# A change to a kernel

A Trainium2 kernel in Tile for eight cores. Each change is traced through the code before it is run; then its result is given, and at the end why.

## The inputs

From the reference program:

~~~python
D_MODEL = 1024
BATCH = 1
SEQ = 256
DEPTH = 1
GDN_HEADS = 8
GDN_DK = 128
GDN_DV = 128
GDN_CONV = 4
GDN_CHUNK = 64
NSA_HEADS = 8
NSA_GROUPS = 2
NSA_DH = 128
CMP_BLOCK = 32
CMP_STRIDE = 16
CMP_HIDDEN = 256
SEL_BLOCK = 64
SEL_TOPN = 16
WINDOW = 512
NSA_Q_BLOCK = 32
FORCE_BONUS = 1000.0
REL_BUCKETS = 32
REL_MAX_DIST = 1024
FFN_HIDDEN = ((8 * D_MODEL + 3 * 256 - 1) // (3 * 256)) * 256
NORM_EPS = 1e-6
GDN_QK_W = GDN_HEADS * GDN_DK
GDN_V_W = GDN_HEADS * GDN_DV
NSA_W = NSA_HEADS * NSA_DH
NSA_KV_W = NSA_GROUPS * NSA_DH
IN_SPLITS = (GDN_QK_W, GDN_QK_W, GDN_V_W, GDN_V_W, GDN_HEADS, GDN_HEADS,
             NSA_W, 6 * NSA_KV_W, 3 * NSA_HEADS, 2 * D_MODEL)
IN_WIDTH = sum(IN_SPLITS)
kernel_name = "hybrid_gdn_nsa_gated_merge_swiglu"
_drawn_inputs = setup_float32
def setup_float32(seed: int = 0) -> dict:
    key = jax.random.key(0)
    ks = jax.random.split(key, 21)
    L = DEPTH
    f32 = jnp.float32
    def nrm(k, shape, scale):
        return jax.random.normal(k, shape, f32) * scale
    dt = jnp.exp(jax.random.uniform(ks[5], (L, GDN_HEADS), f32, math.log(1e-3), math.log(1e-1)))
    return {
        "x": nrm(ks[0], (BATCH, SEQ, D_MODEL), 1.0),
        "norm1_w": 1.0 + nrm(ks[1], (L, D_MODEL), 0.02),
        "w_in": nrm(ks[2], (L, D_MODEL, IN_WIDTH), D_MODEL ** -0.5),
        "conv_w": nrm(ks[3], (L, GDN_CONV, 2 * GDN_QK_W + GDN_V_W), GDN_CONV ** -0.5),
        "a_log": jnp.log(jax.random.uniform(ks[4], (L, GDN_HEADS), f32, 1.0, 16.0)),
        "dt_bias": dt + jnp.log(-jnp.expm1(-dt)),
        "gdn_norm_w": 1.0 + nrm(ks[6], (L, GDN_DV), 0.02),
        "cmp_pe": nrm(ks[7], (L, 2, CMP_BLOCK, NSA_DH), 0.02),
        "cmp_w1": nrm(ks[8], (L, 2, CMP_BLOCK * NSA_DH, CMP_HIDDEN), (CMP_BLOCK * NSA_DH) ** -0.5),
        "cmp_w2": nrm(ks[9], (L, 2, CMP_HIDDEN, NSA_DH), CMP_HIDDEN ** -0.5),
        "q_norm_w": 1.0 + nrm(ks[10], (L, NSA_DH), 0.02),
        "k_norm_w": 1.0 + nrm(ks[11], (L, 3, NSA_DH), 0.02),
        "rel_bias": nrm(ks[12], (REL_BUCKETS, NSA_HEADS), 0.5),
        "w_proj_a": nrm(ks[13], (L, GDN_V_W, D_MODEL), GDN_V_W ** -0.5),
        "w_proj_b": nrm(ks[14], (L, NSA_W, D_MODEL), NSA_W ** -0.5),
        "w_out": nrm(ks[15], (L, D_MODEL, D_MODEL), D_MODEL ** -0.5),
        "norm2_w": 1.0 + nrm(ks[16], (L, D_MODEL), 0.02),
        "w_gate": nrm(ks[17], (L, D_MODEL, FFN_HIDDEN), D_MODEL ** -0.5),
        "w_up": nrm(ks[18], (L, D_MODEL, FFN_HIDDEN), D_MODEL ** -0.5),
        "w_down": nrm(ks[19], (L, FFN_HIDDEN, D_MODEL), FFN_HIDDEN ** -0.5),
    }
def setup_float32(seed=0):
    import zlib
    import numpy as np
    out = dict(_drawn_inputs(seed))
    spreads = {}
    factors = {'norm1_w': 4.28,
     'gdn_norm_w': 8.0,
     'cmp_pe': 43.521,
     'q_norm_w': 8.0,
     'k_norm_w': 8.0,
     'norm2_w': 13.517,
     'rel_bias': 4.98}
    for name, (base, spread) in spreads.items():
        noise = np.random.default_rng([zlib.crc32(name.encode()), seed]).standard_normal(out[name].shape)
        drawn = base * np.exp(spread * noise) if base else spread * noise
        out[name] = jnp.asarray(drawn.astype(out[name].dtype))
    for name, factor in factors.items():
        out[name] = (out[name] * factor).astype(out[name].dtype)
    return out
def setup_inputs():
    return {k: jnp.asarray(v).astype(jnp.bfloat16) for k, v in setup_float32(0).items()}
~~~

## The kernel

This version passes the check below. Parts that the changes do not touch are left out, as marked.

~~~python
import numpy as np
import ml_dtypes
import concourse.bass as bass
import concourse.tile as tile
from concourse import mybir
AF = mybir.ActivationFunctionType
OP = mybir.AluOpType
AX = mybir.AxisListType
F32 = mybir.dt.float32
BF = mybir.dt.bfloat16
NEG = -1e30
EPS = 1e-6
# ... lines 13 to 30 left out
class _InOrder:
    def __init__(self, tc, eng):
        self._tc, self._eng = tc, eng
    def __getattr__(self, name):
# ... lines 35 to 37 left out
        def call(*a, **k):
            r = f(*a, **k)
            if r is not None and hasattr(r, "ins"):
# ... lines 41 to 43 left out
def _consts():
    i = np.arange(128)
    ident = np.eye(128)
    anti = np.eye(128)[::-1]
    upper = (i[:, None] <= i[None]).astype(np.float64)
    mask_lo = np.where(i[:, None] > i[None], 0.0, NEG)
    mask_up = np.where(i[:, None] <= i[None], 0.0, NEG)
    def blk(n):
        return (i[:, None] // n) == (i[None] // n)
    m8 = blk(8)
    m32 = blk(32) & ~blk(8)
    m128 = ~blk(32)
# ... lines 56 to 62 stand in the diff
    oh = (np.arange(32)[:, None] == buck[None]) & (dist >= 0)[None]
    gm = np.where(dist >= 0, 0.0, NEG)[None]
    return [a.astype(np.float32).astype(ml_dtypes.bfloat16) for a in (ident, big, np.concatenate([oh, gm], 0))]
def kernel(tc, ins, outs):
    nc = tc.nc
    V, S, T, G, SY = (_InOrder(tc, e) for e in (nc.vector, nc.scalar, nc.tensor, nc.gpsimd, nc.sync))
# ... lines 69 to 72 left out
    with (
        tc.sbuf_pool(name="sb", bufs=1) as sb,
        tc.sbuf_pool(name="wk", bufs=2) as wk,
        tc.psum_pool(name="ps", bufs=1) as ps,
    ):
        def t_(shape, dt, name):
            return sb.tile(shape, dt, name=name)
        def pg(name, dt=F32, n=512):
            return ps.tile([128, n], dt, name=name, tag="g", bufs=4)
        def pn(name, dt=F32, n=512):
            return ps.tile([128, n], dt, name=name, tag="n", bufs=4)
        def exchange(name, dst, src, mode="repeat", pattern="R p f -> S p R f", sizes=None):
            with tc.collective(replica_groups=GROUPS, shared_outs=[dst], sems=1, stream=name) as cc:
                (recv,) = cc.sems
                inc = cc.remote_dma_broadcast_einops(dst, src, remote_sem=recv, sizes=sizes, **{mode: pattern})
                cc.wait_inc(recv, inc, acquire=[dst])
        def exchange2(name, pairs, pattern, sizes):
            dsts = [d for d, _ in pairs]
            with tc.collective(replica_groups=GROUPS, shared_outs=dsts, sems=1, stream=name) as cc:
                (recv,) = cc.sems
                inc = sum(cc.remote_dma_broadcast_einops(d, p, remote_sem=recv, sizes=sizes, repeat=pattern) for d, p in pairs)
                cc.wait_inc(recv, inc, acquire=dsts)
        AGP = ("repeat", "R (q k) f -> S (R q) k f", {"k": 8})
        w_in = ins["w_in"]
        ident = t_([128, 128], BF, "ident")
# ... lines 98 to 103 left out
        wq_ = t_([128, 8, 128], BF, "wq_")
        wv_ = t_([128, 8, 128], BF, "wv_")
        wab = t_([128, 8, 48], BF, "wab")
        cb = t_([128, 898], BF, "cb")
        vc_ = t_([4, 3, 128], BF, "vc_")
# ... lines 109 to 114 stand in the diff
        gdram = nc.dram_tensor("gdram", [1, 512], BF)
        grow = t_([1, 512], BF, "grow")
        c1src = ins["cmp_w1"][0, 0].rearrange("(r p) c -> p r c", p=128)
        def wload(tile_ap, off, n=128):
            SY.dma_start(out=tile_ap, in_=w_in[0, :, bass.ds(off, n)].rearrange("(k p) c -> p k c", p=128))
        SY.dma_start(out=ident[:], in_=id_d[:])
        S.dma_start(out=x[0][:], in_=ins["x"][0, 0:128, :])
        S.dma_start(out=x[1][:], in_=ins["x"][0, 128:256, :])
        SY.dma_start(out=va[:], in_=ins["norm1_w"][:, :].rearrange("o (k p) -> (o k) p", p=128))
        S.preload_act_table_set("natural_log_exp_and_others")
        spid = nc.sync.partition_id()
        G.dma_start(out=hp2[:, 0:1], in_=ins["a_log"][:, :].to_broadcast([128, 1]))
        G.dma_start(out=hp2[:, 1:2], in_=ins["dt_bias"][:, :].to_broadcast([128, 1]))
        wload(wk_[:], spid * 128 + 1024)
        SY.dma_start(
            out=vc_[:],
            in_=ins["conv_w"][0].rearrange("t (s c) -> t s c", s=3)[:, :, bass.ds(spid * 128, 128)],
        )
        SY.dma_start(out=wab[:, :, 0:24], in_=w_in[0, :, 4096:4120].rearrange("(k p) c -> p k c", p=128))
        SY.dma_start(out=wab[:, :, 24:48], in_=w_in[0, :, 6672:6696].rearrange("(k p) c -> p k c", p=128))
        wload(wq_[:], spid * 128)
        SY.dma_start(out=relb[0:32, :], in_=ins["rel_bias"][:, :])
        SY.dma_start(out=ohs[:], in_=oh_d[:])
        SY.dma_start(out=cb[:], in_=big_d[:])
        wload(wv_[:], spid * 128 + 2048)
        koff = (spid % 4) // 2 * 512 + (spid // 4) * 128 + (5136 + 512)
        wload(wkv[:, :, 0, :], koff)
        wload(wkv[:, :, 1, :], koff + 256)
        SY.dma_start(out=vb[5:21, :], in_=ins["cmp_pe"][0, 0])
        SY.dma_start(out=vb[0:1, :], in_=ins["gdn_norm_w"][:, :])
        SY.dma_start(out=vb[1:2, :], in_=ins["norm2_w"][:, :])
        SY.dma_start(out=vb[2:3, :], in_=ins["q_norm_w"][:, :])
# ... lines 147 to 157 stand in the diff
        V.memset(ones32[:], 1.0)
        ones1 = t_([128, 1], BF, "ones1")
        V.memset(ones1[:], 1.0)
        mhalf = t_([128, 8], F32, "mhalf")
        V.memset(mhalf[:], -0.5)
        vpid = nc.vector.partition_id()
        gpid = nc.gpsimd.partition_id()
        G.dma_start(out=vb[4:5, :], in_=ins["k_norm_w"][0, bass.ds((gpid % 4) // 2 + 1, 1), :])
        pads = []
        for nm_ in "kqv":
            pad = t_([128, 260], BF, "pad" + nm_)
            V.memset(pad[:, 0:3], 0.0)
            pads.append(pad)
        V.memset(relb[32:33, :], 1.0)
        id32 = t_([128, 128], F32, "id32")
        V.tensor_copy(id32[:], ident[:])
# ... lines 174 to 180 stand in the diff
        def rsqrt(out_ap, in_ap, n):
            G.tensor_tensor(out=out_ap, in0=in_ap, in1=mhalf[0:in_ap.shape[0], 0:n], op=OP.pow)
        def warm(n):
            wp = pg("warm")
            for _ in range(n):
                T.matmul(wp[:], lhsT=wz[:, 0:128], rhs=wz[:], start=True, stop=True)
        warm(6)
        vat = pn("vat", BF, 1024)
        T.transpose(vat[:, 0:8], va[:], ident[0:8, 0:8])
# ... lines 190 to 194 left out
        S.activation(junk0[:], x[0][:], AF.Square, accum_out=ssx[:, 0:1])
        S.activation(junk1[:], x[1][:], AF.Square, accum_out=ssx[:, 1:2])
        hT = t_([128, 8, 256], BF, "hT")
        xps = [pn("xp", BF, 1024) for _ in range(3)]
        slot = {0: (0, 0), 1: (0, 1), 2: (0, 2), 3: (0, 3), 4: (1, 0), 5: (1, 1), 6: (1, 2), 7: (2, 0)}
# ... lines 200 to 209 left out
        rstd = t_([128, 2], F32, "rstd")
        vx = t_([128, 2], F32, "vx")
        V.tensor_scalar(vx[:], ssx[:], 1.0 / 1024, EPS, OP.mult, OP.add)
        rsqrt(rstd[:], vx[:], 2)
        cwT = t_([128, 12], F32, "cwT")
        V.tensor_copy(cwT[:], vct[:, 0:12])
        for k in (4, 5, 6):
            S.activation(hT[:, k, :], xsl(k), AF.Copy, scale=n1T[:, k:k + 1])
        for k in (0, 1, 2, 3):
            V.tensor_scalar(hT[:, k, :], xsl(k), n1T[:, k:k + 1], None, OP.mult)
        drs = t_([128, 2, 128], F32, "drs")
        for a in range(2):
            V.tensor_scalar(drs[:, a, :], id32[:], rstd[:, a:a + 1], None, OP.mult)
        V.tensor_scalar(hT[:, 7, :], xsl(7), n1T[:, 7:8], None, OP.mult)
        cdg = t_([128, 12, 128], BF, "cdg")
        for r in range(4, 8):
            S.activation(cdg[:, r, :], ident[:], AF.Copy, scale=cwT[:, r:r + 1])
        for r in range(0, 4):
            G.tensor_scalar(cdg[:, r, :], ident[:], cwT[:, r:r + 1], None, OP.mult)
        up32 = t_([128, 128], F32, "up32")
# ... lines 230 to 235 stand in the diff
        def proj(w, part=None, pp=None):
            pp = pn("pp") if pp is None else pp
            ks = korder if part is None else korder[4 * part:4 * part + 4]
# ... lines 239 to 245 stand in the diff
            for k in range(8):
# ... lines 247 to 253 stand in the diff
        V.tensor_scalar(za[:], abf[:, :, bass.ds(vpid, 1)].rearrange("p a o -> p (a o)"), hp2[:, 1:2], None, OP.add)
        nab = t_([128, 2], F32, "nab")
        V.scalar_tensor_tensor(nab[:], za[:], -1.0, za[:], OP.mult, OP.min)
        rbc = t_([128, 256], F32, "rbc")
        V.tensor_copy(rbc[:], rbp[:, 0:256])
        V.tensor_tensor(pads[0][:, 3:259], ppk, rbc[:], OP.mult)
        nega = t_([128, 1], F32, "nega")
        S.activation(nega[:], hp2[:, 0:1], AF.Exp)
        ez = t_([128, 2], F32, "ez")
        S.activation(ez[:], nab[:], AF.Exp)
        lz = t_([128, 2], F32, "lz")
        S.activation(lz[:], ez[:], AF.Ln, bias=1.0)
        S.preload_act_table_set("exp_and_others")
        kqT = t_([128, 2, 256], BF, "kqT")
        v2T = t_([128, 256], BF, "v2T")
        def conv(pad, tap0):
            cp = pg("cp")
            for i in range(4):
                T.matmul(cp[:, 0:256], lhsT=cdg[:, tap0 + i, :], rhs=pad[:, i:i + 256], start=(i == 0), stop=(i == 3))
            return cp[:, 0:256]
        def silu2(cp, out_ap, nm):
            th = wk.tile([128, 256], F32, name="th" + nm, tag="th", bufs=3)
            S.activation(th[:], cp, AF.Tanh, scale=0.5)
            V.scalar_tensor_tensor(out_ap, th[:], 1.0, cp, OP.add, OP.mult)
        cpk = conv(pads[0], 4)
        sp = t_([128, 2], F32, "sp")
        V.scalar_tensor_tensor(sp[:], za[:], 0.0, lz[:], OP.max, OP.add)
        gd = t_([128, 2], F32, "gd")
        V.tensor_scalar(gd[:], sp[:], nega[:, 0:1], -1.0, OP.mult, OP.mult)
# ... lines 283 to 288 stand in the diff
        T.matmul(rowp[:, 258:260], lhsT=ones32[:], rhs=gd[:], start=True, stop=True)
        V.tensor_tensor(pads[1][:, 3:259], ppq, rbc[:], OP.mult)
        gsel = t_([128, 2, 4], F32, "gsel")
        V.tensor_copy(gsel[:, :, 0:1], abf[:, :, bass.ds(vpid + 8, 1)])
        V.tensor_copy(gsel[:, :, 1:4], abf[:, :, bass.ds(vpid * 3 + 24, 3)])
        silu2(cpk, kqT[:, 0, :], "k")
        cpq = conv(pads[1], 0)
        kkp = pn("kkp")
        kkv = kkp[:].rearrange("p (s c i) -> p c s i", c=2, s=2)
        for c in range(2):
            T.matmul(kkv[:, c, 0, :], lhsT=kqT[:, 0, c * 128:(c + 1) * 128], rhs=kqT[:, 0, c * 128:(c + 1) * 128], start=True, stop=True)
        sqkq = t_([128, 2, 256], BF, "sqkq")
        V.tensor_tensor(sqkq[:, 0, :], kqT[:, 0, :], kqT[:, 0, :], OP.mult)
        ssp = pn("ssp")
        for c in range(2):
            T.matmul(ssp[:, c:c + 1], lhsT=sqkq[:, 0, c * 128:(c + 1) * 128], rhs=ones1[:], start=True, stop=True)
        sgt = t_([128, 2, 4], F32, "sgt")
        S.activation(sgt[:], gsel[:], AF.Tanh, scale=0.5)
# ... lines 307 to 329 stand in the diff
        A128 = t_([128, 2, 128], BF, "A128")
        NT = t_([128, 2, 128], BF, "NT")
# ... lines 332 to 348 stand in the diff
        hbrk = t_([128, 2], F32, "hbrk")
        nsc1 = t_([128, 1], F32, "nsc1")
        Pm = t_([128, 2, 128], BF, "Pm")
        kdec = t_([128, 128], BF, "kdec")
        rv = t_([128, 2, 128], BF, "rv")
        eq = t_([128, 2], F32, "eq")
# ... lines 355 to 361 stand in the diff
        wpb = t_([128, 8, 128], BF, "wpb")
        wot = t_([128, 8, 128], BF, "wot")
        wfg = t_([128, 8, 352], BF, "wfg")
        wfu = t_([128, 8, 352], BF, "wfu")
        wfd = t_([128, 3, 1024], BF, "wfd")
        def gate(ap):
            G.memset(ap, 0.0)
# ... lines 369 to 384 stand in the diff
            SY.dma_start(out=wfu[:], in_=ins["w_up"][0].rearrange("(k p) c -> p k c", p=128))
            SY.dma_start(out=wfd[:, 0:2, :], in_=ins["w_down"][0, 0:256, :].rearrange("(k p) c -> p k c", p=128))
            SY.dma_start(out=wfd[0:96, 2, :], in_=ins["w_down"][0, 256:352, :])
        ya = [t_([128, 128], BF, f"ya{c}") for c in range(2)]
        eva = [t_([128, 8, 128], BF, f"eva{c}") for c in range(2)]
        yb = [t_([128, 128], BF, f"yb{c}") for c in range(2)]
        evb = [t_([128, 8, 128], BF, f"evb{c}") for c in range(2)]
        ft = [0]
        def ftile(n=128):
            ft[0] += 1
            return wk.tile([128, n], BF, name=f"f{ft[0]}", tag=f"f{n}", bufs=14)
        def cp_(c, out_ap, in_ap, scale=None):
            if c == 0:
                if scale is None:
# ... lines 399 to 405 left out
        def gdn():
# ... lines 407 to 409 left out
            for c in range(2):
# ... lines 411 to 415 left out
                eng.tensor_tensor(y[:, 0:128], ident[:], N[c], OP.subtract)
                eng.tensor_tensor(y[:, 128:256], ident[:], Nt[c], OP.subtract)
                n2 = ftile(256)
                cp_(c, n2[:], p[:, 0:256])
                n2s.append(n2)
                Y.append(y)
                yield
            for c in range(2):
                p = pg("r2")
                n2t, n2 = n2s[c][:, 0:128], n2s[c][:, 128:256]
                y1 = Y[c][:, 0:128]
                T.matmul(p[:, 256:384], lhsT=n2, rhs=n2t, start=True, stop=True)
                T.matmul(p[:, 0:256], lhsT=ident[:], rhs=Y[c][:], start=True, stop=False)
                T.matmul(p[:, 0:128], lhsT=n2t, rhs=y1, start=False, stop=False)
                T.matmul(p[:, 128:256], lhsT=y1, rhs=n2t, start=False, stop=True)
# ... lines 431 to 439 stand in the diff
                y2 = Y2[c]
                T.matmul(p[:, 0:256], lhsT=ident[:], rhs=y2[:, 0:256], start=True, stop=False)
                T.matmul(p[:, 0:128], lhsT=y2[:, 256:384], rhs=y2[:, 0:128], start=False, stop=False)
# ... lines 443 to 445 left out
                X.append(xx)
                yield
            ns, Y3, X2 = [], [], []
            for c in range(2):
                p = pg("r4")
                xt = X[c][:, 128:256]
                T.matmul(p[:, 0:128], lhsT=xt, rhs=A32[:, c, :], start=True, stop=True)
                T.matmul(p[:, 128:256], lhsT=A32[:, c, :], rhs=xt, start=True, stop=True)
# ... lines 454 to 551 left out
                j2 = wk.tile([128, 128], BF, name="junko", tag="junko")
# ... lines 553 to 566 left out
            T.matmul(qsp[:, 0:128], lhsT=kqT[:, 1, 128:256], rhs=st[:], start=True, stop=True)
            norm_out(0, o0[:])
            S.activation(qse[:], qsp[:, 0:128], AF.Copy, scale=egc[:, 1:2])
            yield
            v1p = pg("v1p")
# ... lines 572 to 574 left out
            o1p = pg("o1p")
            T.matmul(o1p[:, 0:128], lhsT=Pm[:, 1, :], rhs=vn[:, 1, :], start=True, stop=True)
            o1 = t_([128, 128], F32, "o1")
            V.tensor_tensor(o1[:], o1p[:, 0:128], qse[:], OP.add)
            norm_out(1, o1[:])
            yield
            finish_out(0, o0[:])
            finish_out(1, o1[:])
# ... lines 583 to 718 stand in the diff
            qn = t_([128, 2, 128], BF, "qn")
            qtp = pn("qtp", BF, 1024)
            for a in range(2):
                V.tensor_scalar(qn[:, a, :], qp[:, a * 128:(a + 1) * 128], sq_[:, a:a + 1], None, OP.mult)
# ... lines 723 to 729 stand in the diff
            for w in range(2):
                o = l0[:, w * 128:(w + 1) * 128]
                T.matmul(o, lhsT=anti, rhs=hk[:, 128:256], start=True, stop=False)
                T.matmul(o, lhsT=qT[:, 0:128], rhs=kvs[:, 2 * w, 0:128], start=False, stop=True)
            for w in range(2):
                o = l1[:, w * 256:(w + 1) * 256]
                T.matmul(o, lhsT=anti, rhs=hk[:, 0:256], start=True, stop=False)
                T.matmul(o, lhsT=qT[:, 128:256], rhs=kvs[:, 2 * w:2 * w + 2, 0:128], start=False, stop=True)
# ... lines 738 to 743 left out
            hid = t_([128, 2, 2, 15], F32, "hid")
            V.tensor_tensor(hid[:], e2[:, :, 0, :, 0:15], e2[:, :, 1, :, 1:16], OP.add)
            thh = t_([128, 2, 2, 15], F32, "thh")
# ... lines 747 to 752 stand in the diff
            kcp = pn("kcp")
            for v_ in range(2):
                for j in range(2):
                    T.matmul(kcp[0:15, v_ * 128:(v_ + 1) * 128], lhsT=hs[:, v_, j, :], rhs=cw2[:, v_, j, :], start=(j == 0), stop=(j == 1))
            ssc = t_([15, 1], F32, "ssc")
            j5 = wk.tile([128, 128], BF, name="junkc", tag="junko")
            S.activation(j5[0:15, :], kcp[0:15, 0:128], AF.Square, scale=0.5, accum_out=ssc[:])
            vc = t_([15, 128], BF, "vc")
            S.activation(vc[:], kcp[0:15, 128:256], AF.Copy, scale=0.5)
            V.tensor_reduce(out=nm[:, 1, 1:3], in_=l1[:, 0:512].rearrange("p (w s) -> p w s", w=2), axis=AX.X, op=OP.max, negate=True)
            vcn = t_([15, 1], F32, "vcn")
            V.tensor_scalar(vcn[:], ssc[:], 1.0 / 128, EPS, OP.mult, OP.add)
            rc = t_([15, 1], F32, "rc")
            rsqrt(rc[:], vcn[:], 1)
            for w in range(2):
                S.activation(pr1[:, w, :], l1[:, w * 256:(w + 1) * 256], AF.Exp, bias=nm[:, 1, 1 + w:2 + w], accum_out=sums[:, 1, 1 + w:2 + w])
# ... lines 769 to 771 left out
            V.tensor_tensor(zr[:], zp[:, 0:256].rearrange("p (a c) -> p a c", a=2), rstd[:].unsqueeze(2).to_broadcast([128, 2, 128]), OP.mult)
            S.activation(thz[:], zr[:], AF.Tanh, scale=0.5)
            kcn = t_([15, 128], BF, "kcn")
            V.tensor_scalar(kcn[:], kcp[0:15, 0:128], rc[:, 0:1], 0.5, OP.mult, OP.mult)
            kctp = pn("kctp", BF, 1024)
            T.transpose(kctp[:, 0:15], kcn[:], ident[0:15, 0:15])
# ... lines 778 to 784 stand in the diff
                b0 = 159 if a == 0 else 31
                T.matmul(o, lhsT=anti, rhs=hk[:, b0:b0 + 225:16], start=True, stop=False)
                T.matmul(o, lhsT=qT[:, a * 128:(a + 1) * 128], rhs=kcT[:], start=False, stop=True)
            V.tensor_reduce(out=nm[:, :, 0], in_=lc[:, 0:32].rearrange("p (w s) -> p w s", w=2)[:, :, 0:15], axis=AX.X, op=OP.max, negate=True)
            for a in range(2):
                S.activation(prc[:, a, :], lc[:, 16 * a:15 + 16 * a], AF.Exp, bias=nm[:, a, 0:1], accum_out=sums[:, a, 0:1])
# ... lines 791 to 793 left out
            V.tensor_tensor(cf[:, :, 1:3], rsm[:, :, 1:3], sg[:, :, 2:4], OP.mult)
            ptp = pn("ptp", BF, 1024)
            for w in range(2):
                V.tensor_scalar(pr0[:, w, :], pr0[:, w, :], cf[:, 0, 1 + w:2 + w], None, OP.mult)
                T.transpose(ptp[:, w * 128:(w + 1) * 128], pr0[:, w, :], ident[:])
# ... lines 799 to 801 left out
            V.tensor_tensor(cf[:, :, 0], rsm[:, :, 0], sg[:, :, 1], OP.mult)
            V.tensor_tensor(cf[:, :, 0], cf[:, :, 0], valid, OP.mult)
            ptc = pn("ptc", BF, 1024)
            for a in range(2):
                V.tensor_scalar(prc[:, a, :], prc[:, a, :], cf[:, a, 0:1], None, OP.mult)
                T.transpose(ptc[0:15, a * 128:(a + 1) * 128], prc[:, a, :], ident[:])
            S.copy(pT[0:15, 6:8, :].rearrange("p a b -> p (a b)"), ptc[0:15, 0:256])
            ptp = pn("ptp2", BF, 1024)
            for w in range(2):
                V.tensor_scalar(pr1[:, w, :], pr1[:, w, :], cf[:, 1, 1 + w:2 + w], None, OP.mult)
                for s2 in range(2):
# ... lines 813 to 825 stand in the diff
                    T.matmul(ybp[:, 0:128], lhsT=kvs[:, 2 * w + s2, 128:256], rhs=pT[:, 2 + 2 * w + s2, :], start=(w == 0 and s2 == 0), stop=False)
            T.matmul(ybp[:, 0:128], lhsT=vc[:], rhs=pT[0:15, 7, :], start=False, stop=True)
# ... lines 828 to 844 stand in the diff
        h2 = [t_([128, 128], BF, f"h2{c}") for c in range(2)]
        evh = [t_([128, 8, 128], BF, f"evh{c}") for c in range(2)]
# ... lines 847 to 849 left out
        r2 = [t_([128, 1], F32, f"r2{c}") for c in range(2)]
        r2b = [t_([128, 128], F32, f"r2b{c}") for c in range(2)]
        act = [t_([128, 3, 128], BF, f"act{c}") for c in range(2)]
        pay6 = [t_([128, 8, 128], BF, f"pay6{c}") for c in range(2)]
# ... lines 854 to 856 left out
        def mstage(t):
            mp = pn("mstage")
            for b_, (wt, ev) in enumerate(((wpb, evb), (wpa, eva))):
# ... lines 860 to 878 left out
        def rstage(t):
            s2t = wk.tile([128, 1], F32, name="s2t", tag="s2t")
            V.tensor_reduce(out=s2t[:], in_=ev5[t][:].rearrange("p r a -> p a r"), axis=AX.X, op=OP.add)
            v2_ = wk.tile([128, 1], F32, name="v2_", tag="v2_")
            V.tensor_scalar(v2_[:], s2t[:], 1.0 / 1024, EPS, OP.mult, OP.add)
            rsqrt(r2[t][:], v2_[:], 1)
            d2 = wk.tile([128, 128], F32, name="d2", tag="d2")
            V.tensor_scalar(d2[:], id32[:], r2[t][:, 0:1], None, OP.mult)
            return d2
        def fstage(t, m, d2=None):
            mm = 128 if m < 2 else 96
            fp = pn("fp")
            for u, wt in enumerate((wfg, wfu)):
                for k in range(8):
                    T.matmul(fp[0:mm, u * 128:(u + 1) * 128], lhsT=wt[:, k, m * 128:m * 128 + mm], rhs=evh[t][:, k, :], start=(k == 0), stop=(k == 7))
            if d2 is not None:
                rp = pg("r2p")
                T.matmul(rp[:, 0:128], lhsT=ones32[:], rhs=d2[:], start=True, stop=True)
                V.tensor_copy(r2b[t][:], rp[:, 0:128])
            gs = wk.tile([128, 128], F32, name="gs", tag="gs")
            V.tensor_tensor(gs[0:mm], fp[0:mm, 0:128], r2b[t][0:mm, :], OP.mult)
            sl = wk.tile([128, 128], F32, name="sl", tag="sl")
# ... lines 901 to 916 stand in the diff
            T.matmul(fo[:, 0:128], lhsT=x2b[t][:], rhs=ident[:], start=True, stop=False)
            for r in range(8):
                T.matmul(fo[:, 0:128], lhsT=ident[:], rhs=ev6[t][:, r, :], start=False, stop=(r == 7))
            V.tensor_copy(ob[t][:], fo[:, 0:128])
            exchange(f"out{t}", evo[t][:], ob[t][:])
# ... lines 922 to 938 stand in the diff
~~~

## The check

Each version is built for the chip and then run in the instruction-level simulator with its race detector on. The run must end, and the outputs must be finite and agree with the reference within bounds. A version can fail by a data race, a semaphore race, a deadlock, NaN or inf, wrong values, a read of memory that it has not written, or a refusal by the build. The simulator fills memory that was never written with NaN and refuses most reads of bytes that still belong to an earlier tile. Tile gives a tile its slot at its first write; tiles of one tag take their slots in the order in which the code first writes them, while other ready work may be reordered; a deadlock over slots is found when the kernel is built. The race detector takes semaphore waits and drains, with what follows from them, as order. Queue order serves between TensorE's matmuls and transposes, except in the row-tile case below; on another engine it does not order a compute instruction's write after an earlier compute instruction's read, whatever the distance. It also counts as data races, when nothing orders them, two engines on one PSUM bank and 32-partition quadrant, reads included; two matmuls from different row tiles of one tiling mode into one bank and quadrant; and two Pool instructions in which different Q7 cores both read or both write the same 16 partitions, the cores being counted from each operand's start partition. A wait on an engine's compute instruction covers its earlier compute instructions. Most reads of SBUF or PSUM bytes last written under another tensor's name are refused, padding included.

## Change 1, to the kernel above

~~~diff
--- before.py
+++ after.py
@@ -56,7 +56,8 @@
     valid = np.zeros((128, 2))
     valid[:, 0] = i >= 31
     valid[:, 1] = 1
-    big = np.concatenate([anti, upper, mask_lo, mask_up, m8, m32, m128, valid], 1)
+    mlo8 = np.where(m8 & (i[:, None] > i[None]), 0.0, NEG)
+    big = np.concatenate([anti, upper, mask_lo, mask_up, mlo8, m32, m128, valid], 1)
     dist = 255 - np.arange(512)
     d = np.maximum(dist, 0)
     buck = np.where(d < 16, d, 15 + sum((d >= e).astype(np.int64) for e in BUCKET_EDGES))
@@ -109,6 +110,7 @@
         vb = t_([21, 128], BF, "vb")
         wkv = t_([128, 8, 2, 128], BF, "wkv")
         wcr = t_([128, 8, 128], BF, "wcr")
+        cw2 = t_([128, 2, 2, 128], BF, "cw2")
         wnq = t_([128, 8, 128], BF, "wnq")
         cw1 = [t_([128, 8, 256], BF, f"cw1{h}") for h in range(2)]
         hk = t_([128, 384], BF, "hk")
@@ -147,11 +149,12 @@
         SY.dma_start(out=vb[3:4, :], in_=ins["k_norm_w"][0, 0:1, :])
         wload(wcr[:], (spid % 4) // 2 * 256 + (spid // 4) * 128 + 5136)
         SY.dma_start(out=cw1[0][:], in_=c1src[:, 0:8, :])
+        SY.dma_start(out=cw1[1][:], in_=c1src[:, 8:16, :])
         def loads_b():
             SY.dma_start(out=gdram[:, :], in_=grow[:])
-            SY.dma_start(out=cw1[1][:], in_=c1src[:, 8:16, :])
+            wload(wnq[:], spid * 128 + 4112)
+            SY.dma_start(out=cw2[:], in_=ins["cmp_w2"][0].rearrange("v (j p) d -> p v j d", p=128))
             SY.dma_start(out=hk[:], in_=bass.AP(gdram[:, :].tensor, 0, [[1, 128], [1, 384]]))
-            wload(wnq[:], spid * 128 + 4112)
         wz = t_([128, 512], BF, "wz")
         V.memset(wz[:], 0.0)
         ones32 = t_([128, 128], F32, "ones32")
@@ -174,7 +177,7 @@
         anti = cb[:, 0:128]
         mlo = cb[:, 256:384]
         mup = cb[:, 384:512]
-        m8 = cb[:, 512:640]
+        mlo8 = cb[:, 512:640]
         m32 = cb[:, 640:768]
         m128 = cb[:, 768:896]
         valid = cb[:, 896:898]
@@ -230,6 +233,8 @@
         G.tensor_copy(up32[:], cb[:, 128:256])
         hTh = t_([128, 8, 128], BF, "hTh")
         rstdh = t_([128, 1], F32, "rstdh")
+        for r in range(8, 12):
+            G.tensor_scalar(cdg[:, r, :], ident[:], cwT[:, r:r + 1], None, OP.mult)
         G.tensor_copy(hTh[:], hT[:, :, bass.ds(gpid % 2 * 128, 128)])
         G.tensor_copy(rstdh[:], rstd[:, bass.ds(gpid % 2, 1)])
         xs = t_([128, 2, 128], BF, "xs")
@@ -239,7 +244,9 @@
             for k in ks:
                 T.matmul(pp[:, 0:256], lhsT=w[:, k, :], rhs=hT[:, k, :], start=(k == korder[0]), stop=(k == korder[-1]))
             return pp if part == 0 else pp[:, 0:256]
+        warm(5)
         ppk = proj(wk_)
+        warm(2)
         abp = pg("abp")
         abv = abp[:, 0:96].rearrange("p (a c) -> p a c", a=2)
         for a in range(2):
@@ -247,7 +254,6 @@
                 T.matmul(abv[:, a, :], lhsT=hT[:, k, a * 128:(a + 1) * 128], rhs=wab[:, k, :], start=(k == 0), stop=(k == 7))
         rbp = pg("rbp")
         T.matmul(rbp[:, 0:256], lhsT=ones32[:], rhs=drs[:].rearrange("p a c -> p (a c)"), start=True, stop=True)
-        ppq = proj(wq_)
         abf = t_([128, 2, 48], F32, "abf")
         V.tensor_tensor(abf[:], abv, rstd[:].unsqueeze(2).to_broadcast([128, 2, 48]), OP.mult)
         za = t_([128, 2], F32, "za")
@@ -283,6 +289,7 @@
         gu = t_([128, 2, 128], F32, "gu")
         for c in range(2):
             V.tensor_scalar(gu[:, c, :], cb[:, 128:256], gd[:, c:c + 1], None, OP.mult)
+        ppq = proj(wq_)
         rowp = pn("rowp")
         T.matmul(rowp[:, 0:256], lhsT=ones32[:], rhs=gu[:].rearrange("p a c -> p (a c)"), start=True, stop=True)
         T.matmul(rowp[:, 256:258], lhsT=up32[:], rhs=gd[:], start=True, stop=True)
@@ -307,23 +314,27 @@
         gc = t_([128, 4], F32, "gc")
         V.tensor_copy(gc[:], rowp[:, 256:260])
         tlo = t_([128, 2, 128], F32, "tlo")
+        tlo8 = t_([128, 2, 128], F32, "tlo8")
         tup = t_([128, 2, 128], F32, "tup")
         dlo = t_([128, 2, 128], F32, "dlo")
+        dlo8 = t_([128, 2, 128], F32, "dlo8")
         dup = t_([128, 2, 128], F32, "dup")
+        sg = t_([128, 2, 4], F32, "sg")
+        ssk = t_([128, 2], F32, "ssk")
+        rks = t_([128, 2], F32, "rks")
+        arow = t_([128, 2], F32, "arow")
+        rk = t_([128, 2], F32, "rk")
+        brk = t_([128, 2], F32, "brk")
+        def tlo_op(dst, c, mask):
+            V.scalar_tensor_tensor(dst[:, c, :], rowp[:, c * 128:(c + 1) * 128], -1.0, mask, OP.mult, OP.add)
         for c in range(2):
-            V.scalar_tensor_tensor(tlo[:, c, :], rowp[:, c * 128:(c + 1) * 128], -1.0, mlo, OP.mult, OP.add)
-            S.activation(dlo[:, c, :], tlo[:, c, :], AF.Exp, bias=gc[:, c:c + 1])
-        sg = t_([128, 2, 4], F32, "sg")
+            tlo_op(tlo8, c, mlo8)
+            S.activation(dlo8[:, c, :], tlo8[:, c, :], AF.Exp, bias=gc[:, c:c + 1])
         V.tensor_scalar(sg[:], sgt[:], 0.5, 0.5, OP.mult, OP.add)
-        ssk = t_([128, 2], F32, "ssk")
         V.tensor_scalar(ssk[:], ssp[:, 0:2], 4 * EPS, None, OP.add)
-        rks = t_([128, 2], F32, "rks")
         V.reciprocal(rks[:], ssk[:])
-        arow = t_([128, 2], F32, "arow")
         V.tensor_tensor(arow[:], sg[:, :, 0], rks[:], OP.mult)
-        rk = t_([128, 2], F32, "rk")
         rsqrt(rk[:], ssk[:], 2)
-        brk = t_([128, 2], F32, "brk")
         Am = t_([128, 2, 128], BF, "Am")
         A8 = t_([128, 2, 128], BF, "A8")
         A32 = t_([128, 2, 128], BF, "A32")
@@ -332,17 +343,18 @@
         ntps = [pg("ntp", BF, 1024) for _ in range(2)]
         gp = pn("gp")
         T.matmul(gp[0:1, :], lhsT=relb[:], rhs=ohs[:], start=True, stop=True)
-        ppv = proj(wv_)
+        ppv = proj(wv_, 0)
         thq = wk.tile([128, 256], F32, name="thq", tag="th", bufs=3)
         S.activation(thq[:], cpq, AF.Tanh, scale=0.5)
+        S.copy(grow[:], gp[0:1, :])
+        loads_b()
         for c in range(2):
-            V.scalar_tensor_tensor(Am[:, c, :], kkv[:, c, 0, :], arow[:, c:c + 1], dlo[:, c, :], OP.mult, OP.mult)
-            V.tensor_tensor(A8[:, c, :], Am[:, c, :], m8, OP.mult)
+            V.scalar_tensor_tensor(A8[:, c, :], kkv[:, c, 0, :], arow[:, c:c + 1], dlo8[:, c, :], OP.mult, OP.mult)
             T.transpose(ntps[c][:, 0:128], A8[:, c, :], ident[:])
+            if c == 0:
+                ppv = proj(wv_, 1, ppv)
         V.tensor_copy(NT[:, 0, :], ntps[0][:, 0:128])
         S.copy(NT[:, 1, :], ntps[1][:, 0:128])
-        S.copy(grow[:], gp[0:1, :])
-        loads_b()
         ngc = t_([128, 2], F32, "ngc")
         egc = t_([128, 2], F32, "egc")
         ekd = t_([128, 1], F32, "ekd")
@@ -355,7 +367,6 @@
         vec = t_([128, 21], F32, "vec")
         gw2 = t_([128, 1], F32, "gw2")
         zs = t_([128, 2, 128], F32, "zs")
-        cw2 = t_([128, 2, 2, 128], BF, "cw2")
         wgz = t_([128, 8, 128], BF, "wgz")
         wmg = t_([128, 8, 2, 128], BF, "wmg")
         wpa = t_([128, 8, 128], BF, "wpa")
@@ -369,16 +380,13 @@
         def loads_kv():
             gate(wgz[0:1, 0, 0:1])
             wload(wgz[:], spid * 128 + 3072)
-            SY.dma_start(out=cw2[:], in_=ins["cmp_w2"][0].rearrange("v (j p) d -> p v j d", p=128))
+            wload(wmg[:, :, 0, :], spid * 128 + 6696)
         def loads_cmp():
-            gate(wmg[0:1, 0, 0, 0:1])
-            wload(wmg[:, :, 0, :], spid * 128 + 6696)
+            gate(wmg[0:1, 0, 1, 0:1])
             wload(wmg[:, :, 1, :], spid * 128 + 7720)
             SY.dma_start(out=wpb[:], in_=ins["w_proj_b"][0].rearrange("(p k) c -> p k c", k=8))
             SY.dma_start(out=wpa[:], in_=ins["w_proj_a"][0].rearrange("(p k) c -> p k c", k=8))
             SY.dma_start(out=wot[:], in_=ins["w_out"][0].rearrange("(p k) c -> p k c", k=8))
-        def loads_ffn():
-            gate(wfg[0:1, 0, 0:1])
             SY.dma_start(out=wfg[:], in_=ins["w_gate"][0].rearrange("(k p) c -> p k c", p=128))
         def loads_ffn2():
             gate(wfu[0:1, 0, 0:1])
@@ -431,9 +439,7 @@
                 y2 = ftile(384)
                 cp_(c, y2[:], p[:, 0:384])
                 Y2.append(y2)
-                if c == 0:
-                    for cc_ in range(2):
-                        G.tensor_tensor(A32[:, cc_, :], Am[:, cc_, :], m32, OP.mult)
+                G.tensor_tensor(A32[:, c, :], Am[:, c, :], m32, OP.mult)
                 yield
             for c in range(2):
                 p = pg("r3")
@@ -583,136 +589,135 @@
         pT = t_([128, 8, 128], BF, "pT")
         mgp = []
         sgm = t_([128, 2, 256], F32, "sgm")
-        def mgates():
-            for b_ in range(2):
-                mp = pn("mp")
-                for k in range(8):
-                    T.matmul(mp[:, 0:256], lhsT=wmg[:, k, b_, :], rhs=hT[:, k, :], start=(k == 0), stop=(k == 7))
-                mr = wk.tile([128, 256], F32, name="mr", tag="mr")
-                V.tensor_tensor(mr[:], mp[:, 0:256], rbc[:], OP.mult)
-                mt = wk.tile([128, 256], F32, name="mt", tag="mt")
-                S.activation(mt[:], mr[:], AF.Tanh, scale=0.5)
-                G.tensor_scalar(sgm[:, b_, :], mt[:], 0.5, 0.5, OP.mult, OP.add)
-            G.tensor_copy(xs[:, 0, :], x[0][:, bass.ds(gpid * 128, 128)])
-            G.tensor_copy(xs[:, 1, :], x[1][:, bass.ds(gpid * 128, 128)])
+        def mgates(b_):
+            mp = pg("mp")
+            for k in range(8):
+                T.matmul(mp[:, 0:256], lhsT=wmg[:, k, b_, :], rhs=hT[:, k, :], start=(k == 0), stop=(k == 7))
+            mgp.append(mp)
+        def mgates2(b_):
+            mr = wk.tile([128, 256], F32, name="mr", tag="mr")
+            V.tensor_tensor(mr[:], mgp[b_][:, 0:256], rbc[:], OP.mult)
+            mt = wk.tile([128, 256], F32, name="mt", tag="mt")
+            S.activation(mt[:], mr[:], AF.Tanh, scale=0.5)
+            G.tensor_scalar(sgm[:, b_, :], mt[:], 0.5, 0.5, OP.mult, OP.add)
         def nsa():
             kvp = pn("kvp")
             def kvmm(ks):
                 for k in ks:
                     T.matmul(kvp[:, 0:256], lhsT=hTh[:, k, :], rhs=wkv[:, k, :, :].rearrange("p a c -> p (a c)"), start=(k == 0), stop=(k == 7))
             kvmm(range(4))
-            for r in range(8, 12):
-                S.activation(cdg[:, r, :], ident[:], AF.Copy, scale=cwT[:, r:r + 1])
+            V.tensor_tensor(pads[2][:, 3:259], ppv, rbc[:], OP.mult)
+            tlo_op(tlo, 0, mlo)
+            S.activation(dlo[:, 0, :], tlo[:, 0, :], AF.Exp, bias=gc[:, 0:1])
             yield
             kvmm(range(4, 8))
-            V.scalar_tensor_tensor(kqT[:, 1, :], thq[:], 1.0, cpq, OP.add, OP.mult)
-            yield
-            V.tensor_tensor(pads[2][:, 3:259], ppv, rbc[:], OP.mult)
+            vbt = pn("vbt", BF, 1024)
+            T.transpose(vbt[:, 0:21], vb[:], ident[0:21, 0:21])
+            V.tensor_copy(vec[:], vbt[:, 0:21])
+            tlo_op(tlo, 1, mlo)
+            S.activation(dlo[:, 1, :], tlo[:, 1, :], AF.Exp, bias=gc[:, 1:2])
+            V.scalar_tensor_tensor(Am[:, 0, :], kkv[:, 0, 0, :], arow[:, 0:1], dlo[:, 0, :], OP.mult, OP.mult)
+            yield
+            crp = proj(wcr, 0)
+            V.scalar_tensor_tensor(Am[:, 1, :], kkv[:, 1, 0, :], arow[:, 1:2], dlo[:, 1, :], OP.mult, OP.mult)
             ssn = t_([128, 1], F32, "ssn")
             j3 = wk.tile([128, 128], BF, name="junkk", tag="junko")
             S.activation(j3[:], kvp[:, 0:128], AF.Square, scale=rstdh[:, 0:1], accum_out=ssn[:])
-            for c in range(2):
-                T.matmul(kkv[:, c, 1, :], lhsT=kqT[:, 0, c * 128:(c + 1) * 128], rhs=kqT[:, 1, c * 128:(c + 1) * 128], start=True, stop=True)
-            yield
+            yield
+            crp = proj(wcr, 1, crp)
+            V.scalar_tensor_tensor(kqT[:, 1, :], thq[:], 1.0, cpq, OP.add, OP.mult)
             vk = t_([128, 1], F32, "vk")
             V.tensor_scalar(vk[:], ssn[:], 1.0 / 128, EPS, OP.mult, OP.add)
             rkn = t_([128, 1], F32, "rkn")
             rsqrt(rkn[:], vk[:], 1)
+            yield
+            craw = t_([128, 256], F32, "craw")
+            V.tensor_tensor(craw[:], crp, rbc[:], OP.mult)
+            for c in range(2):
+                T.matmul(kkv[:, c, 1, :], lhsT=kqT[:, 0, c * 128:(c + 1) * 128], rhs=kqT[:, 1, c * 128:(c + 1) * 128], start=True, stop=True)
             pay1 = t_([128, 256], BF, "pay1")
             S.activation(pay1[:, 128:256], kvp[:, 128:256], AF.Copy, scale=rstdh[:, 0:1])
+            yield
             cpv = conv(pads[2], 8)
-            yield
-            vbt = pn("vbt", BF, 1024)
-            T.transpose(vbt[:, 0:21], vb[:], ident[0:21, 0:21])
-            V.tensor_copy(vec[:], vbt[:, 0:21])
-            thv = wk.tile([128, 256], F32, name="thv", tag="th", bufs=3)
-            S.activation(thv[:], cpv, AF.Tanh, scale=0.5)
             yield
             kn = t_([128, 128], BF, "kn")
             V.tensor_scalar(kn[:], kvp[:, 0:128], rkn[:, 0:1], rstdh[:, 0:1], OP.mult, OP.mult)
             knp = pn("knp", BF, 1024)
             T.transpose(knp[:, 0:128], kn[:], ident[:])
-            yield
-            V.scalar_tensor_tensor(v2T[:], thv[:], 1.0, cpv, OP.add, OP.mult)
+            rpe = t_([128, 16, 16], BF, "rpe")
+            V.tensor_tensor(rpe[:], craw[:].rearrange("p (n r) -> p r n", r=16), vec[:, 5:21].unsqueeze(2).to_broadcast([128, 16, 16]), OP.add)
+            thv = wk.tile([128, 256], F32, name="thv", tag="th", bufs=3)
+            S.activation(thv[:], cpv, AF.Tanh, scale=0.5)
             yield
             V.tensor_scalar(pay1[:, 0:128], knp[:, 0:128], vec[:, 4:5], None, OP.mult)
             ev1 = t_([128, 8, 256], BF, "ev1")
             exchange("kv", ev1[:], pay1[:])
             loads_kv()
-            crp = proj(wcr, 0)
-            yield
-            crp = proj(wcr, 1, crp)
-            S.activation(egc[:], gc[:, 0:2], AF.Exp)
-            S.activation(ekd[:], gc[:, 0:1], AF.Exp, bias=gc[:, 2:3], scale=-1.0)
-            V.tensor_scalar(ngc[:], gc[:, 0:2], -1.0, None, OP.mult)
-            V.tensor_tensor(tup[:, 0, :], rowp[:, 0:128], mup, OP.add)
-            yield
-            V.tensor_tensor(tup[:, 1, :], rowp[:, 128:256], mup, OP.add)
-            S.activation(dup[:, 0, :], tup[:, 0, :], AF.Exp, bias=ngc[:, 0:1])
-            craw = t_([128, 256], F32, "craw")
-            V.tensor_tensor(craw[:], crp, rbc[:], OP.mult)
-            yield
-            rpe = t_([128, 16, 16], BF, "rpe")
-            V.tensor_tensor(rpe[:], craw[:].rearrange("p (n r) -> p r n", r=16), vec[:, 5:21].unsqueeze(2).to_broadcast([128, 16, 16]), OP.add)
-            S.activation(dup[:, 1, :], tup[:, 1, :], AF.Exp, bias=ngc[:, 1:2])
-            G.tensor_tensor(sqkq[:, 1, :], kqT[:, 1, :], kqT[:, 1, :], OP.mult)
-            G.tensor_scalar(gw2[:], vec[:, 0:1], 0.5, None, OP.mult)
-            yield
             cmpp = pn("cmpp")
             def cmm(rs):
                 for r in rs:
                     T.matmul(cmpp[0:16, 0:256], lhsT=rpe[:, r, :], rhs=cw1[r // 8][:, r % 8, :], start=(r == 0), stop=(r == 15))
             cmm(range(4))
-            V.tensor_tensor(Pm[:, 0, :], kkv[:, 0, 1, :], dup[:, 0, :], OP.mult)
-            yield
+            yield
+            V.scalar_tensor_tensor(v2T[:], thv[:], 1.0, cpv, OP.add, OP.mult)
             cmm(range(4, 8))
-            V.tensor_tensor(Pm[:, 1, :], kkv[:, 1, 1, :], dup[:, 1, :], OP.mult)
-            V.scalar_tensor_tensor(nsc1[:], arow[:, 1:2], -1.0, egc[:, 1:2], OP.mult, OP.mult)
-            yield
-            ssq_ = pn("ssq_")
-            for c in range(2):
-                T.matmul(ssq_[:, c:1 + c], lhsT=sqkq[:, 1, c * 128:(c + 1) * 128], rhs=ones1[:], start=True, stop=True)
-            V.tensor_scalar(eq[:], ssq_[:, 0:2], 4 * EPS, EPS * 128, OP.add, OP.mult)
+            S.activation(egc[:], gc[:, 0:2], AF.Exp)
+            S.activation(ekd[:], gc[:, 0:1], AF.Exp, bias=gc[:, 2:3], scale=-1.0)
             yield
             cmm(range(8, 12))
+            V.tensor_scalar(ngc[:], gc[:, 0:2], -1.0, None, OP.mult)
+            V.tensor_tensor(tup[:, 0, :], rowp[:, 0:128], mup, OP.add)
             yield
             cmm(range(12, 16))
+            V.tensor_tensor(tup[:, 1, :], rowp[:, 128:256], mup, OP.add)
+            S.activation(dup[:, 0, :], tup[:, 0, :], AF.Exp, bias=ngc[:, 0:1])
+            yield
             cpart = t_([16, 256], F32, "cpart")
             V.tensor_copy(cpart[:], cmpp[0:16, 0:256])
-            yield
             ctp = pn("ctp")
             for j in range(2):
                 T.transpose(ctp[:, j * 16:(j + 1) * 16], cpart[:, j * 128:(j + 1) * 128], id32[0:16, 0:16])
+            S.activation(dup[:, 1, :], tup[:, 1, :], AF.Exp, bias=ngc[:, 1:2])
+            yield
             pay2 = t_([128, 32], F32, "pay2")
             V.tensor_copy(pay2[:], ctp[:, 0:32])
             ev2 = t_([128, 8, 32], F32, "ev2")
             exchange("cmp", ev2[:], pay2[:])
+            V.tensor_tensor(Pm[:, 0, :], kkv[:, 0, 1, :], dup[:, 0, :], OP.mult)
+            yield
+            V.tensor_tensor(Pm[:, 1, :], kkv[:, 1, 1, :], dup[:, 1, :], OP.mult)
+            V.scalar_tensor_tensor(nsc1[:], arow[:, 1:2], -1.0, egc[:, 1:2], OP.mult, OP.mult)
+            G.tensor_tensor(sqkq[:, 1, :], kqT[:, 1, :], kqT[:, 1, :], OP.mult)
+            G.tensor_scalar(gw2[:], vec[:, 0:1], 0.5, None, OP.mult)
             loads_cmp()
-            loads_ffn()
-            kvs = t_([128, 4, 256], BF, "kvs")
-            G.tensor_copy(kvs[:], ev1[:, bass.ds(gpid // 4 * 4, 4), :])
             yield
             qp = pn("qp")
             zp = pn("zp")
             def tokmm(p, w, a, ks):
                 for k in ks:
                     T.matmul(p[:, a * 128:(a + 1) * 128], lhsT=hT[:, k, a * 128:(a + 1) * 128], rhs=w[:, k, :], start=(k == 0), stop=(k == 7))
+            ssqn = t_([128, 2], F32, "ssqn")
             for a in range(2):
                 tokmm(qp, wnq, a, range(4))
                 yield
                 tokmm(qp, wnq, a, range(4, 8))
+                if a == 1:
+                    for a_ in range(2):
+                        j4 = wk.tile([128, 128], BF, name="junkq", tag="junko")
+                        S.activation(j4[:], qp[:, a_ * 128:(a_ + 1) * 128], AF.Square, scale=rstd[:, a_:a_ + 1], accum_out=ssqn[:, a_:a_ + 1])
                 yield
-            ssqn = t_([128, 2], F32, "ssqn")
-            for a in range(2):
-                j4 = wk.tile([128, 128], BF, name="junkq", tag="junko")
-                S.activation(j4[:], qp[:, a * 128:(a + 1) * 128], AF.Square, scale=rstd[:, a:a + 1], accum_out=ssqn[:, a:a + 1])
+            ssq_ = pn("ssq_")
+            for c in range(2):
+                T.matmul(ssq_[:, c:1 + c], lhsT=sqkq[:, 1, c * 128:(c + 1) * 128], rhs=ones1[:], start=True, stop=True)
+            V.tensor_scalar(eq[:], ssq_[:, 0:2], 4 * EPS, EPS * 128, OP.add, OP.mult)
             vq = t_([128, 2], F32, "vq")
             V.tensor_scalar(vq[:], ssqn[:], 1.0 / 128, EPS, OP.mult, OP.add)
             rq = t_([128, 2], F32, "rq")
             rsqrt(rq[:], vq[:], 2)
+            kvs = t_([128, 4, 256], BF, "kvs")
+            V.tensor_copy(kvs[:], ev1[:, bass.ds(vpid // 4 * 4, 4), :])
             e2 = t_([128, 2, 2, 2, 16], F32, "e2")
             G.tensor_copy(e2[:].rearrange("p v h j n -> p (v h) (j n)"), ev2[:, bass.ds(gpid // 4 * 4, 4), :])
-            tokmm(zp, wgz, 0, range(8))
             yield
             sq_ = t_([128, 2], F32, "sq_")
             V.scalar_tensor_tensor(sq_[:], rq[:], 128 ** -0.5, rstd[:], OP.mult, OP.mult)
@@ -723,7 +728,6 @@
                 T.transpose(qtp[:, a * 128:(a + 1) * 128], qn[:, a, :], ident[:])
             qT = t_([128, 256], BF, "qT")
             V.tensor_scalar(qT[:], qtp[:, 0:256], vec[:, 2:3], None, OP.mult)
-            tokmm(zp, wgz, 1, range(8))
             yield
             l0 = pn("l0")
             l1 = pn("l1")
@@ -747,6 +751,8 @@
             S.activation(thh[:], hid[:], AF.Tanh, scale=0.5)
             hs = t_([128, 2, 2, 15], BF, "hs")
             V.scalar_tensor_tensor(hs[:].rearrange("p a b c -> p (a b c)"), thh[:].rearrange("p a b c -> p (a b c)"), 1.0, hid[:].rearrange("p a b c -> p (a b c)"), OP.add, OP.mult)
+            tokmm(zp, wgz, 0, range(8))
+            tokmm(zp, wgz, 1, range(8))
             for w in range(2):
                 S.activation(pr0[:, w, :], l0[:, w * 128:(w + 1) * 128], AF.Exp, bias=nm[:, 0, 1 + w:2 + w], accum_out=sums[:, 0, 1 + w:2 + w])
             yield
@@ -778,7 +784,7 @@
             kcT = t_([128, 15], BF, "kcT")
             V.tensor_scalar(kcT[:], kctp[:, 0:15], vec[:, 3:4], None, OP.mult)
             V.scalar_tensor_tensor(zs[:].rearrange("p a c -> p (a c)"), thz[:].rearrange("p a c -> p (a c)"), 1.0, zr[:].rearrange("p a c -> p (a c)"), OP.add, OP.mult)
-            yield
+            yield "z"
             lc = pn("lc")
             for a in range(2):
                 o = lc[:, 16 * a:15 + 16 * a]
@@ -813,13 +819,14 @@
                     T.transpose(ptp[:, (2 * w + s2) * 128:(2 * w + s2 + 1) * 128], pr1[:, w, s2 * 128:(s2 + 1) * 128], ident[:])
             S.copy(pT[:, 2:6, :].rearrange("p a b -> p (a b)"), ptp[:, 0:512])
             yield
+            mgates(0)
             ybp = pn("ybp")
             for w in range(2):
                 T.matmul(ybp[:, 0:128], lhsT=kvs[:, 2 * w, 128:256], rhs=pT[:, w, :], start=(w == 0), stop=False)
             T.matmul(ybp[:, 0:128], lhsT=vc[:], rhs=pT[0:15, 6, :], start=False, stop=True)
             V.tensor_copy(yb[0][:], ybp[:, 0:128])
             yield
-            mgates()
+            mgates(1)
             ybp = pn("ybp2")
             for w in range(2):
                 for s2 in range(2):
@@ -828,17 +835,23 @@
             V.tensor_copy(yb[1][:], ybp[:, 0:128])
             yield
         gg, nn = gdn(), nsa()
+        END = object()
         for step in range(22):
             next(gg, None)
             next(nn, None)
-        END = object()
-        while next(nn, END) is not END:
-            pass
-        while next(gg, END) is not END:
-            pass
-        exchange2("y0", [(evb[0][:], yb[0][:]), (eva[0][:], ya[0][:])], AGP[1], AGP[2])
-        exchange2("y1", [(evb[1][:], yb[1][:]), (eva[1][:], ya[1][:])], AGP[1], AGP[2])
+        while True:
+            r = next(nn, END)
+            if r == "z":
+                next(gg, None)
+            if r is END:
+                break
+        exchange2("y0", [(eva[0][:], ya[0][:]), (evb[0][:], yb[0][:])], AGP[1], AGP[2])
+        exchange2("y1", [(eva[1][:], ya[1][:]), (evb[1][:], yb[1][:])], AGP[1], AGP[2])
         loads_ffn2()
+        for b_ in range(2):
+            mgates2(b_)
+        for a in range(2):
+            G.tensor_copy(xs[:, a, :], x[a][:, bass.ds(gpid * 128, 128)])
         S.preload_act_table_set("silu_and_others")
         mx = [t_([128, 128], BF, f"mx{c}") for c in range(2)]
         evm = [t_([128, 8, 128], BF, f"evm{c}") for c in range(2)]
@@ -901,16 +914,17 @@
             S.activation(sl[0:mm], gs[0:mm], AF.Silu)
             V.tensor_tensor(act[t][0:mm, m, :], sl[0:mm], fp[0:mm, 128:256], OP.mult)
         def dstage(t):
-            for hf in range(2):
-                dp = pg("dp")
-                for m in range(3):
-                    mm = 128 if m < 2 else 96
-                    T.matmul(dp[:], lhsT=act[t][0:mm, m, :], rhs=wfd[0:mm, m, hf * 512:(hf + 1) * 512], start=(m == 0), stop=(m == 2))
-                o = pay6[t][:, 4 * hf:4 * hf + 4, :].rearrange("p s c -> p (s c)")
-                if hf == 0:
-                    V.tensor_scalar(o, dp[:], r2[t][:, 0:1], None, OP.mult)
+            dps = [pg("dp") for _ in range(4)]
+            for m in range(3):
+                mm = 128 if m < 2 else 96
+                for h in range(4):
+                    T.matmul(dps[h][:, 0:256], lhsT=act[t][0:mm, m, :], rhs=wfd[0:mm, m, h * 256:(h + 1) * 256], start=(m == 0), stop=(m == 2))
+            for h in range(4):
+                o = pay6[t][:, 2 * h:2 * h + 2, :].rearrange("p s c -> p (s c)")
+                if h % 2 == 0:
+                    V.tensor_scalar(o, dps[h][:, 0:256], r2[t][:, 0:1], None, OP.mult)
                 else:
-                    S.activation(o, dp[:], AF.Copy, scale=r2[t][:, 0:1])
+                    S.activation(o, dps[h][:, 0:256], AF.Copy, scale=r2[t][:, 0:1])
             exchange(f"rs{t}", ev6[t][:], pay6[t][:], "rearrange", "R p S f -> S p R f")
         def ostage(t):
             fo = pn("fo")
@@ -922,17 +936,20 @@
             SY.dma_start(out=outs[0][0, t * 128:(t + 1) * 128, :], in_=evo[t][:].rearrange("p r c -> p (r c)"))
         mstage(0)
         mstage(1)
+        warm(5)
         xstage(0)
+        warm(4)
         d2 = rstage(0)
         fstage(0, 0, d2)
         xstage(1)
         fstage(0, 1)
+        d2 = rstage(1)
         fstage(0, 2)
         dstage(0)
-        d2 = rstage(1)
         fstage(1, 0, d2)
         fstage(1, 1)
+        ostage(0)
         fstage(1, 2)
         dstage(1)
-        ostage(0)
+        warm(4)
         ostage(1)
~~~

### Trace

1. The hunks, in order.
- `big` columns 512:640 become `mlo8` (same width); the view `m8` is renamed.
- `cw2` is declared earlier. The `cw1[1]`, `wnq` and `cw2` loads move; the `hk` load goes last in `loads_b`.
- `cdg[8:12]` moves from S to G.
- `warm(5)` and `warm(2)` are added (tag g). `ppq` moves behind `gu` (tag n).
- `tlo8`/`dlo8` are new; `tlo`/`dlo`/`Am` move into `nsa`. `A8` comes directly from `dlo8`. `ppv` is split in halves.
- `wmg` halves load in `loads_kv` and `loads_cmp`; `loads_ffn` is folded in.
- `A32` is made per `c`.
- `mgates` is split, with `mp` on tag g held in `mgp`. `nsa` is reordered, `kvs` moves to V, `zp` comes later, and `yield "z"` appears.
- The driver loop changes, the `exchange2` pairs swap, and `xs` comes later.
- `dstage` uses four banks; the tail is reordered with `warm`.

2. Does the mask change keep the values? `mlo8` is 0 where row > column inside an 8-block and NEG elsewhere. `tlo8 = -rowp + mlo8`, and Exp with bias `gc` gives the decay or 0. The old `Am*m8` was the same product with one extra bf16 rounding. No other printed line uses `m8`, and `Am` still carries `mlo`. `A8` takes one PSUM input (`kkv`) and one SBUF tensor, so the Trainium skill's PSUM page, which allows VectorE a single PSUM tensor input, is kept.

3. Loads. `grow` is written by `S.copy(grow[:], gp[0:1, :])` before `loads_b()`. The `hk` read of `gdram` still follows the `gdram` write, now two DMAs later. `wnq`, `cw2` and `cw1[1]` are issued before their readers (`tokmm`, `kcp`, `cmm`). `wmg[:, :, 0, :]` arrives at `loads_kv`, before `mgates(0)`. The gate touches only `wmg[0:1,0,1,0:1]`, which the following `wload` overwrites as an ordinary write after write. `wfg` needs no gate for its values.

4. `cdg[8:12]` on G: SBUF operands, all from partition 0, so each Q7 core keeps its own 16 partitions. `cwT` is written above it. The reader `conv(pads[2], 8)` is in `nsa` step 6.

5. Tag n, four slots. Does the order of first writes jam?
- `ppq` comes after `ppk` is freed by `pads[0]`. Then `rowp`, `kkp` and `ssp` make four with `ppq`.
- `gp` takes the slot freed by `pads[1]`. `ppv` takes `ssp`'s, freed by `ssk`.
- `kvp` takes `gp`'s, freed by the `grow` copy, which is now ahead.
- `vbt` (step 2) takes `ppv`'s, freed by `pads[2]` in step 1. `crp` (3) takes `vbt`'s after `vec`.
- `knp` (7) takes `crp`'s after `craw` (5). `cmpp` (8) finds `kvp` free after `kn`.
- `ctp` (12) finds `rowp` free after `tup[:, 1]` (11). `kkp` ends at `Pm[:, 1]` (14).
- Later, `qp` and `ssq_`; then `qtp`, `l0`, `l1`; `zp` is first written after `hs`, alongside `l0` and `l1`; `kcp` makes four.
Every needed release is emitted earlier, so no cycle shows. Any `pn` tile in the left-out gdn lines cannot be counted.

6. Tag g. `cpq` now lives to step 4, `cpv` from 6 to 9, and the `ntps` end before gdn. One gdn tile per printed step fits. `mgp` holds two banks from after "z" until `mgates2`, when gdn has taken its last step; the next `warm` comes behind those reads. `dstage` takes all four: `dps[0..3]` wait for earlier tag g tiles, among them `x2p`, `warm` and `r2p`, which have no later dependency. Each group has its own bank, so a start flag cannot clear another group's bits. Evacuation needs only `r2[t]`, already made.

7. Is `Am` written before it is read? Each trip calls gdn first, then `nsa`. `Am[:, 0]` is written in `nsa` step 2 and `Am[:, 1]` in step 3. The first gdn loop uses steps 1 and 2, so the r2 loop is steps 3 and 4: `A32[:, 0]` is in gdn step 3, `A32[:, 1]` in step 4. Each write precedes its read by one step. r4 reads `A32` at about 7 and 8.

8. Other gdn inputs. `v2T`, `egc` and `ekd` come at step 9, `ngc` at 10, `Pm[:, 0]` at 13, `Pm[:, 1]` and `nsc1` at 14, `eq` at 19. The old steps were 7 for `v2T`, 9 for `egc`/`ekd`/`ngc`, 12 and 13 for `Pm`, 14 for `eq`. The hidden gdn lines between r4 and `norm_out` decide who reads them; the print does not show it.

9. Does gdn finish? Now 22 calls plus one at "z". The final call must run `finish_out(0/1)`, which sits after the yield behind `norm_out(1)`. If gdn has exactly 22 yields, segment 23 does it, right after `zs` is written just above `yield "z"`. `norm_out(0)` then falls in about segment 20 or 21, behind `eq` at `nsa` step 19. Printed `nsa` yields put `qT` at 20 and the `pr0` yield at 21 or later. "z" is therefore call 22 without a hidden yield, 23 or more with one. Left-out lines hold that count. A "z" in the first loop would drop a gdn step, but the placement directly behind `zs` fits the count that works.

10. PSUM sharing in `kkp`: `kkv[:, c, 1, :]` is written in step 5 after V's `Am` reads of the same tile. Tile orders two engines on one tensor, and the matmul's flag clears bits, not the `c, 0` data. The `ppv` and `crp` halves together cover `korder` once, with start on the first and stop on the last.

11. `kvs` on V with `vpid // 4 * 4`: `vpid` already indexes V operands, and the shape [128, 4, 256] matches `ev1`. The exchange acquires `ev1`, so the dependency follows the tile. `l0` reads `kvs` two steps later.

12. Tail. `mgates2` writes `sgm` before `mstage`, Tanh precedes the silu preload, and `xs` is made before the stages. `d2 = rstage(1)` follows `xstage(1)`, and `r2b[1]` is made in `fstage(1, 0)`. `ostage(0)` follows `dstage(0)`, so rs0 is sent before anything waits on it, alike on all cores. `pay6` slices 2h:2h+2 match 256 columns of `wfd`.

13. Forecast: no printed line yields a fault. The riskiest access is the gdn/`nsa` interleave; the printed part closes with `Am` at steps 2 and 3 against `A32` at gdn steps 3 and 4, and `finish_out` behind `zs`. The remaining doubt is a read before its write in the hidden gdn steps.

Verdict before the run: it passes the check (chance of passing: 72 in 100).

### Result

The version passed the check.

## Why change 1 passed

A near version deadlocked:

~~~text
concourse.bass_interp.DeadlockException: Deadlock detected!
Tile pp_476 (needed by I-477, InstMatmult from kernel.py::39) is waiting for a slot of tag 'n' of pool 'ps' (bufs=4); all of that tag's slots are held by kkp_344, kvp_446, pp_386, rowp_328.
If the tiles on a line above must be live at the same time, raise bufs= for their tag or give some of them another tag.
Core 0, ins I-478, InstMatmult from kernel.py::39 deadlocked waiting for instruction I-477, InstMatmult from kernel.py::39 to start in instruction I-478
Core 0, ins I-479, InstMatmult from kernel.py::39 deadlocked waiting for instruction I-478, InstMatmult from kernel.py::39 to start in instruction I-479
~~~

From that version to this one:

~~~diff
--- before.py
+++ after.py
@@ -607,8 +607,12 @@
                     T.matmul(kvp[:, 0:256], lhsT=hTh[:, k, :], rhs=wkv[:, k, :, :].rearrange("p a c -> p (a c)"), start=(k == 0), stop=(k == 7))
             kvmm(range(4))
+            V.tensor_tensor(pads[2][:, 3:259], ppv, rbc[:], OP.mult)
             tlo_op(tlo, 0, mlo)
             S.activation(dlo[:, 0, :], tlo[:, 0, :], AF.Exp, bias=gc[:, 0:1])
             yield
             kvmm(range(4, 8))
+            vbt = pn("vbt", BF, 1024)
+            T.transpose(vbt[:, 0:21], vb[:], ident[0:21, 0:21])
+            V.tensor_copy(vec[:], vbt[:, 0:21])
             tlo_op(tlo, 1, mlo)
             S.activation(dlo[:, 1, :], tlo[:, 1, :], AF.Exp, bias=gc[:, 1:2])
@@ -628,7 +632,6 @@
             rsqrt(rkn[:], vk[:], 1)
             yield
-            V.tensor_tensor(pads[2][:, 3:259], ppv, rbc[:], OP.mult)
-            vbt = pn("vbt", BF, 1024)
-            T.transpose(vbt[:, 0:21], vb[:], ident[0:21, 0:21])
+            craw = t_([128, 256], F32, "craw")
+            V.tensor_tensor(craw[:], crp, rbc[:], OP.mult)
             for c in range(2):
                 T.matmul(kkv[:, c, 1, :], lhsT=kqT[:, 0, c * 128:(c + 1) * 128], rhs=kqT[:, 1, c * 128:(c + 1) * 128], start=True, stop=True)
@@ -636,7 +639,4 @@
             S.activation(pay1[:, 128:256], kvp[:, 128:256], AF.Copy, scale=rstdh[:, 0:1])
             yield
-            craw = t_([128, 256], F32, "craw")
-            V.tensor_tensor(craw[:], crp, rbc[:], OP.mult)
-            V.tensor_copy(vec[:], vbt[:, 0:21])
             cpv = conv(pads[2], 8)
             yield
~~~

The tightest place is the four slots of PSUM tag `n` once `nsa` starts. When `crp = proj(wcr, 0)` makes its first matmul, `kkp` is still needed (`Am`, the `kkv[:, c, 1, :]` products, `Pm`), `rowp` is still needed (`tup`; the `tlo` reads stand before it), and `kvp` is still needed (`pay1`, `kn`). Only `ppv`'s slot can turn over. In the passing version its one reader, `V.tensor_tensor(pads[2][:, 3:259], ppv, rbc[:], OP.mult)`, stands in the first `nsa` step; `vbt` then takes the slot and gives it up at `V.tensor_copy(vec[:], vbt[:, 0:21])` in the second step, and `crp` enters in the third.

The near version put the `pads[2]` multiply and `vbt` after `crp`. Its message names the wait and the holders: `pp_476` waits while `kkp_344, kvp_446, pp_386, rowp_328` hold the tag. Both `pp` tiles get their name inside `proj`. The numbers rise in code order, so `pp_386`, between `kkp_344` and `kvp_446`, is `ppv`, and `pp_476`, after `kvp_446`, is `crp`. The matmuls of `crp` wait for a slot whose release sits behind them in the traced order. A later place alone would hold the `pads[2]` multiply back only behind earlier VectorE work that itself waits, since this kernel's `_InOrder` keeps each engine's instructions in program order. Between the two stand `gdn` steps whose matmuls queue behind `crp` on TensorE, and whose copies, where they run on VectorE, come before the multiply there; the lines that choose the engine of those copies are left out. The later `kkv` matmuls, which `kkp`'s release needs, queue behind `crp` on TensorE as well. The rule, from the message and the terms of the check, is `bufs=4` with tiles of one tag first written in code order.

On a chip. No chip run of this version is shown, and a pass in the simulator leaves that open.

The trace in hindsight. The forecast was right. Step 5 decided it: it follows `ppv`, `vbt`, `crp`, `knp` through one slot and names each release, which is the near version's fault line. Its "`gp` takes the slot freed by `pads[1]`" holds too: the `pads[1]` multiply reads `ppq` and stands before `gp`'s matmul. Step 2's "one extra bf16 rounding" changes no value, since `m8` held only 0 and 1. Step 3's "two DMAs later" is loose: two DMAs, `wnq` and `cw2`, lie between, so `hk` is the third DMA after the `gdram` write. Step 8 left the hidden gdn readers open and step 9 rested its yield count on left-out lines; the pass settles both for this build.

To carry over. When first writes of PSUM tiles sharing a tag are reordered, list the tiles live at each new first write and, where they fill the tag's slots, check that some holder's last use does not wait for it, by data or behind other work that is kept in program order.
